# A change to a kernel

A Trainium2 kernel in raw Bass. Each change is traced through the code before it is run; then its result is given, and at the end why.

## The inputs

From the reference program:

~~~python
D_MODEL = 2048
BATCH = 1
SEQ = 256
DEPTH = 2
CHUNK = 64
N_A_LAYERS = DEPTH // 2
N_B_LAYERS = DEPTH - N_A_LAYERS
HG_KDIM = 128
HG_HEADS = D_MODEL // HG_KDIM
HG_VDIM = D_MODEL // HG_HEADS
HG_FDIM = HG_HEADS * HG_KDIM
HG_BLOCK = CHUNK // 4
FOX_HDIM = 128
FOX_HEADS = D_MODEL // FOX_HDIM
Q_BLOCK = 128
FORGET_BIAS_INIT = 2.0
EPS = 1e-6
DEPTH_2 = 1
RNN_WIDTH = D_MODEL
RNN_BLOCKS = 16
CONV_WIDTH = 4
RG_C = 8.0
N_HEADS = 16
HEAD_DIM = D_MODEL // N_HEADS
KV_RANK = 512
IDX_HEADS = 16
IDX_DIM = 64
TOPK_MAX = 256
PEER_HEADS = 8
PEER_KEYS = 128
PEER_EXPERTS = PEER_KEYS * PEER_KEYS
PEER_QDIM = 256
PEER_TOPK = 16
PEER_CHUNK = 128
SPLITS = (RNN_WIDTH, N_HEADS * HEAD_DIM, KV_RANK, IDX_HEADS * IDX_DIM, IDX_DIM, IDX_HEADS, D_MODEL, D_MODEL)
IN_WIDTH = sum(SPLITS)
_drawn_inputs = setup_inputs
def setup_inputs(seed=0):
    out = dict(first_inputs(seed))
    for name, value in second_inputs(seed + 1).items():
        if name != "x":
            out[name + "_2"] = value
    return out
def setup_inputs(seed=0):
    import zlib
    import numpy as np
    out = dict(_drawn_inputs(seed))
    spreads = {}
    factors = {'k_norm_w': 3.372,
     'b_q_norm_w': 3.721,
     'b_out_norm_w': 2.962,
     'rg_ba_2': 19.397,
     'rg_bx_2': 11.483,
     'kv_norm_g_2': 4.129,
     'idx_ln_g_2': 3.333,
     'idx_ln_b_2': 5.631,
     'conv_b_2': 3.027,
     'norm_ffn_g_2': 3.403}
    for name, (base, spread) in spreads.items():
        noise = np.random.default_rng([zlib.crc32(name.encode()), seed]).standard_normal(out[name].shape)
        drawn = base * np.exp(spread * noise) if base else spread * noise
        out[name] = __import__('jax').numpy.asarray(drawn.astype(out[name].dtype))
    for name, factor in factors.items():
        out[name] = (out[name] * factor).astype(out[name].dtype)
    return out
~~~

## The kernel

This version passes the check below. Parts that the changes do not touch are left out, as marked.

~~~python
from contextlib import ExitStack
import concourse.bass as bass
from concourse import mybir
ALU = mybir.AluOpType
ACT = mybir.ActivationFunctionType
AX = mybir.AxisListType
F32 = mybir.dt.float32
F32R = mybir.dt.float32r
F16 = mybir.dt.float16
U32 = mybir.dt.uint32
ds = bass.ds
P = 128
D = 2048
T = 256
KC = D // P
NT = T // P
# ... lines 17 to 27 left out
KV_RANK = 512
RC = KV_RANK // P
IDX_HEADS = 16
IDX_DIM = 64
# ... lines 32 to 38 left out
BJ = 32
BLOCKS = P // BJ
TG = T // BJ
GROUPS = 4
LAST = P // GROUPS
DENSE = T - LAST
TURNS = DENSE // TG
ROWS = SLOTS_PER_TOKEN // GROUPS
ROW_TURNS = {
    "U1": [n for n in range(3, BJ) if n % 2 == 1 or n >= TURNS],
    "V0": [n for n in range(BJ) if n % 4 != 3 and n != 20 or n == 23],
    "U2": [n for n in range(BJ) if n % 2 == 1 or n >= TURNS - 2],
    "V1": [0, 1, 2, 4] + [n for n in range(9, BJ) if n % 4 != 3],
    "U3": [n for n in range(TURNS + 1) if n % 2 == 1 or n >= TURNS],
# ... lines 53 to 72 left out
PRM["idx_g"] = PRM["ckv"] + RC
PRM["idx_b"] = PRM["idx_g"] + 1
NPRM = PRM["idx_b"] + 1
UNITS = {"A": 64, "OA": 16, "FG": 1, "F": 64, "OF": 16, "X": 13, "C": 64, "OC": 16, "Q": 16,
         "U0": 32, "U1": 32, "V0": 32, "U2": 32, "V1": 32, "U3": 32, "V2": 32, "V3": 32}
BASE = {}
_n = 0
for _k, _v in UNITS.items():
    BASE[_k] = _n
# ... lines 82 to 84 left out
PER_PAIR = 8
# ... lines 86 to 89 left out
PAIRED = BLOCKS - 2
SUM_BANKS = {0: (6, 2, 3, 7, 4, 5, 0, 1), 1: (6, 4, 5, 7, 0, 1, 2, 3), 3: (2, 3, 6, 7, 4, 5, 0, 1)}
PAIR_BANKS = ((0, 1, 2, 3), (4, 5, 0, 1))
SUMS = [FH // 2 if q // 2 == PAIRED else FH for q in range(2 * BLOCKS)]
ADDED = [sum(SUMS[:q]) for q in range(2 * BLOCKS + 1)]
BANKS_DONE = [ADDED[q] - q for q in range(2 * BLOCKS + 1)]
NORM_UNIT = {"A": BASE["A"], "F": BASE["FG"], "C": BASE["X"], "Q": BASE["Q"]}
# ... lines 97 to 101 left out
def unit(i, c, per_unit, more):
    return i * (PER_PAIR * per_unit) + (c * per_unit + more)
def program(nc, x_fm, prm_h, f_bias_h, w_in_a, w_out_a, w_fgate, w_kv, w_in_b, w_out_b, w_latent, w_ikey, w_iquery, w_in_c,
            rg_wa, rg_wx, w_uk, w_uv, w_out_c, w_q, keys1, keys2, peer_u, peer_v, peer_u_rows, out):
    ctx = ExitStack()
    with ctx:
        def sb_in(stack, name, shape, dt=F32):
            return stack.enter_context(nc.sbuf_tensor(name, shape, dt))
        def sem(name):
            return ctx.enter_context(nc.semaphore(name))
# ... lines 112 to 133 left out
        pacer = ones[:, :].bitcast(F16)
# ... lines 135 to 151 left out
        kw_fm = sq[:, 1, 0:T]
        sp = sb_in(layers, "sp", [P, 8, KC])
        B = [ctx.enter_context(nc.psum_tensor(f"bank{b}", [P, 512], F32)) for b in range(8)]
        w_loaded = [sem(f"w_loaded{s}") for s in range(RAW)]
        hi_ready = sem("hi_ready")
        lo_ready = sem("lo_ready")
        mm_done = sem("mm_done")
        sp_passed = sem("sp_passed")
        params_in = sem("params_in")
        first_half_in = sem("first_half_in")
        x_in = [sem(f"x_in{c}") for c in range(4)]
        consts_ready = sem("consts_ready")
        decay_step = sem("decay_step")
        x_ready = sem("x_ready")
        x_next_to_last = sem("x_next_to_last")
        sq_ready = sem("sq_ready")
        sq_next_to_last = sem("sq_next_to_last")
        sq_added = sem("sq_added")
        sq_summed = sem("sq_summed")
        first_added = sem("first_added")
        ss_done = sem("ss_done")
        rstd_ready = sem("rstd_ready")
        weighed = sem("weighed")
        uh_ready = sem("uh_ready")
        ul_ready = sem("ul_ready")
        hf_ready = sem("hf_ready")
        hh_ready = sem("hh_ready")
        hl_ready = sem("hl_ready")
        mixed = sem("mixed")
        oh_ready = sem("oh_ready")
        ol_ready = sem("ol_ready")
        def per_stage(stage, names):
            return {n: sem(f"{stage}_{n}") for n in names.split()}
        sA = per_stage("A", "z_scaled fz_read qz_ready vf_ready vt_done v_ready sig_ready gate_read f_ready lv_done at_ready o_done o_read "
                            "osq_ready oss_done ors_ready")
# ... lines 187 to 194 stand in the diff
        sQ = per_stage("Q", "keys_in kt_done kt_ready qp_ready sc_done sc_ready sub_ready gexp_ready slots_step "
# ... lines 196 to 201 stand in the diff
        q_a = sb_in(m, "q_a", [P, W2])
        QL = [sb_in(m, f"QL{n}", [P, W2]) for n in range(LEVELS + 1)]
        KL = [sb_in(m, f"KL{n}", [P, W2]) for n in range(LEVELS + 1)]
        TL = [sb_in(m, f"TL{n}", [P, W2 >> n]) for n in range(LEVELS)]
        lmask = sb_in(m, "lmask", [P, LEVELS, P // 2])
        x = ExitStack()
# ... lines 208 to 288 left out
        crs = sb_in(x, "crs", [P, T])
        kw = sb_in(x, "kw", [P, NT, IDX_DIM + IDX_HEADS])
        kc = sb_in(x, "kc", [P, NT, IDX_DIM])
        kdup = sb_in(x, "kdup", [P, NT, 2, IDX_DIM])
        kst = sb_in(x, "kst", [P, 4, NT])
        kiT = sb_in(x, "kiT", [P, T])
        qi = sb_in(x, "qi", [P, 2, W2])
        relu = sb_in(x, "relu", [P, 4, SC])
        epsv_c = sb_in(x, "epsv_c", [P, T])
# ... lines 298 to 344 left out
        hot_a = [sb_in(m, f"hot_a{n}", [P, TG // 2, P, 2], F16) for n in range(2)]
        hot_b = [sb_in(m, f"hot_b{n}", [P, TG // 2, BJ, 2], F16) for n in range(2)]
        gates_b = [sb_in(m, f"gates_b{n}", [P, TG // 2, 2, BJ, 2], F16) for n in range(2)]
        iota_h = sb_in(m, "iota_h", [P, P, 2], F16)
# ... lines 349 to 354 left out
        slotT = sb_in(m, "slotT", [P, 2, T], F16)
        gT = sb_in(m, "gT", [P, T // 2, 2, 2], F16)
        g_low = [sb_in(m, f"g_low{n}", [P, BJ, TG]) for n in range(2)]
# ... lines 358 to 360 left out
        g_sum = [sb_in(m, f"g_sum{n}", [P, BJ, TG]) for n in range(2)]
# ... lines 362 to 369 left out
        x_turned = sb_in(x, "x_turned", [P, D])
        x.close()
        rows = [sb_in(m, f"rows{n}", [P, D // 2]) for n in range(2)]
        x = ExitStack()
        ident_r = sb_in(x, "ident_r", [P, P], F32R)
        x.close()
# ... lines 376 to 381 stand in the diff
        unscaled = {"A": (uh_a, hl), "F": (kh, kl), "C": (uh_c, ul_c), "Q": (uh_q, ul_q)}
        def col(name, j):
            return prm[:, ds(j + PRM[name], 1)] if not isinstance(j, int) else prm[:, PRM[name] + j:PRM[name] + j + 1]
        def chunk(t, j, n=1):
            return t[:, ds(j, n), :].rearrange("p k t -> p (k t)")
        def first_squares(g):
            return chunk(first_sq, 2 * g, 2)
        def halves(t, h):
            return t.rearrange("p (b two r) -> p b two r", two=2, r=h)
# ... lines 391 to 408 left out
        def over(t, n):
            return t.unsqueeze(2).broadcast_to([P, t.shape[1], n])
        block = ctx.enter_context(nc.Block())
        @block.sync
        def _(eng):
            def load(i, c, src):
                if past_zero(unit(i, c, 2, 2 - 2 * RAW)):
                    eng.wait_ge(mm_done, unit(i, c, 2, 2 - 2 * RAW))
                    eng.sem_inc(sp_passed, 1)
                if c != 0 or not isinstance(i, int):
                    eng.dma_start(raw[:, c % RAW, :], src).then_inc(w_loaded[c % RAW], 16)
            def one(w, n):
                return w[ds(n, 1)].rearrange("o p n -> p (o n)")
            def pairs(stage, sources, more=None):
                def body(i):
                    for r, (w, at) in enumerate(sources):
                        for j in range(2):
                            load(i, BASE[stage] + 2 * r + j, one(w, i * 2 + (at + j)))
# ... lines 427 to 431 left out
            def row(stage, w, n, first=0):
                for c in range(n):
                    load(0, BASE[stage] + first + c, one(w, c))
# ... lines 435 to 437 left out
            first = one(w_in_a, HEADS)
# ... lines 439 to 450 left out
            row("X", w_latent, RC)
            row("X", w_ikey, 1, RC)
            row("X", w_iquery, PEER_HEADS, RC + 1)
            def small(i):
                if past_zero(i * 2):
                    eng.wait_ge(sC["kv_done"], i * 2)
                    eng.sem_inc(sp_passed, 1)
                else:
                    eng.wait_ge(mm_done, 2 * (BASE["X"] + RC))
# ... lines 460 to 462 left out
                for dst, src in ((wa, rg_wa), (wx, rg_wx)):
                    eng.dma_start(dst[:, :, :], src[ds(i * 2, 2)].rearrange("n c d -> c n d")).then_inc(sC["small_in"], 16)
            pairs("C", [(w_in_c, 0), (w_in_c, HEADS), (w_in_c, 2 * HEADS), (w_in_c, 3 * HEADS)], small)
            row("OC", w_out_c, KC)
            eng.wait_ge(mixed, MIX_AT["C"] + PAIRS)
# ... lines 468 to 479 stand in the diff
            eng.wait_ge(sQ["stored"], 16 * 4)
        @block.gpsimd
        def _(eng):
            eng.memset(ones[:, :], 1.0)
            eng.memset(eps[:, :], EPS)
# ... lines 485 to 517 left out
            v_rows = peer_v.rearrange("u p (j d) -> (u p j) d", j=2)
            def tokens_in(f):
                for q in range(GROUPS):
                    eng.dma_start(x_half[q * LAST:(q + 1) * LAST, :], x_rows[:, f * D // 2:(f + 1) * D // 2]).then_inc(sQ["x_in"], 16)
            def add_dots(b, n):
                z = acts[b % 2][:, n, :]
                eng.wait_ge(sQ["z_step"], 2 * (b * BJ + n) + 1)
                eng.tensor_tensor(z, z_parts[:, n % 2, 0:DENSE], z_parts[:, n % 2, DENSE:2 * DENSE], ALU.add).then_inc(sQ["z_step"], 1)
            def fetch_row(n):
                if n >= 4 * ROWS:
                    return
                if n >= 2:
                    eng.wait_ge(sQ["row_taken"], n - 1)
                kind, r = n // ROWS, n % ROWS
                eng.indirect_dma_start(out=rows[n % 2][:, :], out_offset=None, in_=peer_u_rows if kind < 2 else v_rows,
                                       in_offset=bass.IndirectOffsetOnAxis(ap=row_of[:, kind, r:r + 1], axis=0)).then_inc(row_in[n % 2], 16)
                if n == ROWS + 1:
                    tokens_in(1)
            for name, b in PEER_ORDER:
                for n in range(BJ):
                    if name == "U":
                        add_dots(b, n)
                    if (name, b, n) == ("U", 0, X_ROWS_AT):
                        eng.wait_ge(sQ["x_kept"], PER_PAIR)
                        eng.dma_start(x_rows, x_turned[0:LAST, :]).then_inc(sQ["x_out"], 16)
                    if (name, b, n) == ("U", 0, X_ROWS_AT + 3):
                        eng.wait_ge(sQ["x_out"], 16)
                        tokens_in(0)
                    if (name, b, n) == ("U", 1, 1):
                        eng.wait_ge(sQ["slots_step"], 4)
# ... lines 548 to 552 left out
        def _(eng):
# ... lines 554 to 740 left out
            def f_scores(i):
                eng.wait_ge(s["kn_ready"], i + 1)
# ... lines 743 to 756 left out
            def f_body(i, first):
                if past_zero(i):
                    eng.wait_ge(s["kn_ready"], i)
# ... lines 760 to 782 left out
                eng.wait_ge(s["krs_ready"], i + 1)
# ... lines 784 to 792 left out
            eng.wait_ge(s["ones_ready"], 1)
            pair_loop(f_body)
            out_projection("OF", "F", "C", 3, {(0, 6): (f_values,), (1, 4): (f_norm,)})
            s = sX
            u = BASE["X"]
            first_unscaled("C", u, latent_bank(0))
# ... lines 799 to 812 stand in the diff
                    n = 4 * g + q
                    if past_zero(n - 3):
                        eng.wait_ge(sX["relu_ready"], n - 3)
                    pr = slice(IDX_DIM * (q % 2), IDX_DIM * (q % 2 + 1))
                    for t in range(NT):
                        a = (q // 2) * T + t * P
                        last = eng.matmul(B[4 + n % 4][:, t * P:t * P + (t + 1) * P], qi[pr, g % 2, a:a + P], kiT[pr, 0:(t + 1) * P],
                                          start=True, stop=True)
                    last.then_inc(sX["rel_done"], 1)
            for g in range(4):
                bank = 3 if g % 2 == 0 else 2
                if past_zero(g - 1):
                    eng.wait_ge(s["qi_ready"], g - 1)
# ... lines 826 to 837 stand in the diff
            eng.wait_ge(sX["ckv_ready"], 1)
            def last_index_scores():
                index_scores(3)
                pace(B[1])
            def c_transpose(i):
                eng.wait_ge(s["p_ready"], i + 1)
# ... lines 844 to 848 left out
            def c_body(i, first):
# ... lines 850 to 858 left out
                if first:
                    eng.wait_ge(sX["relu_ready"], IDX_HEADS)
# ... lines 861 to 870 left out
                if first:
                    eng.wait_ge(sX["ckv_low"], 1)
# ... lines 873 to 910 left out
            s = sQ
# ... lines 912 to 914 left out
            last.then_inc(s["kt_done"], 1)
            def key_scores(g):
                eng.wait_ge(s["qp_ready"], g + 1)
                if g == 0:
                    eng.wait_ge(s["kt_ready"], 1)
# ... lines 920 to 926 left out
            for g in range(PEER_HEADS):
# ... lines 928 to 930 left out
                for j in range(2):
# ... lines 932 to 934 left out
                    elif g < 2:
                        product(0, c, outs[j], uh_q, ul_q, None, None, g == 0)
                    else:
                        product(0, c, outs[j], hh, hl, (hl_ready, SPLIT_AT["Q"]) if g == 2 and j == 0 else None, None, j == 0)
                if g >= 1:
                    key_scores(g - 1)
            key_scores(PEER_HEADS - 1)
# ... lines 942 to 947 stand in the diff
                    last = eng.matmul(B[6 + c % 2][:, 2 * t * BJ:2 * (t + 1) * BJ], hot_a[c % 2][:, t // 2, :, t % 2],
                                      gates_b[c % 2][:, t // 2, :, :, t % 2].rearrange("p g b -> p (g b)"), start=True, stop=True)
                last.then_inc(s["g_done"], 1)
            def turn_tokens(c):
                if c == 0:
                    eng.wait_ge(hl_ready, SPLIT_AT["Q"] + FH)
# ... lines 954 to 967 left out
            def dots(b, i, c):
                n = i * PER_PAIR + (b * BJ + c)
# ... lines 970 to 972 left out
                c += BASE[f"U{b}"]
# ... lines 974 to 983 left out
            def slots_of_tokens():
                eng.wait_ge(s["x_kept"], PER_PAIR)
# ... lines 986 to 991 left out
            def u_block(b):
                def body(i):
                    for c in range(PER_PAIR):
# ... lines 995 to 997 left out
                        if b >= 1 and not (isinstance(i, int) and i * PER_PAIR + c >= TURNS):
# ... lines 999 to 1004 left out
                        if b == 0 and isinstance(i, int) and i > 0 and c == PER_PAIR - 3:
                            slots_of_tokens()
                body(0)
                with eng.Fori(1, BJ // PER_PAIR - 1) as i:
                    body(i)
                body(BJ // PER_PAIR - 1)
# ... lines 1011 to 1028 left out
            def v_block(b):
                def bank_is_free(f, m):
# ... lines 1031 to 1033 left out
                    elif b == BLOCKS - 1:
# ... lines 1035 to 1042 left out
                def half(f):
                    q = 2 * b + f
                    ends = b == BLOCKS - 1 and f == 1
                    for c in range(BJ // 2 - 2 if ends else BJ // 2):
                        k0_ = BASE[f"V{b}"] + f * BJ // 2 + c
# ... lines 1048 to 1066 left out
                def last_units_by_bank(q):
                    def one(c, m):
                        for j in range(2):
                            last = wide_products(B[SUM_BANKS[b][m]], BASE[f"V{b}"] + BJ // 2 + c, c, j, m, False, c == BJ // 2 - 1 and j == 1)
                        if c == BJ // 2 - 1 and m < FH - 1:
                            last.then_inc(s["bank_done"], 1)
                        return last
                    eng.wait_ge(s["al_ready"], (q + 1) * (BJ // 2) - 1)
                    eng.wait_ge(lo_ready, 2 * ALL_UNITS - 2)
                    for m in range(FH // 2):
                        one(BJ // 2 - 2, m)
                    eng.wait_ge(s["al_ready"], (q + 1) * (BJ // 2))
                    eng.wait_ge(lo_ready, 2 * ALL_UNITS)
                    for m in range(FH // 2):
                        one(BJ // 2 - 1, m)
                    for m in range(FH // 2, FH):
# ... lines 1083 to 1085 left out
                        one(BJ // 2 - 2, m)
                        last = one(BJ // 2 - 1, m)
# ... lines 1088 to 1090 left out
            def paired_v_block(b):
                for f in range(2):
                    q = 2 * b + f
                    for c in range(BJ // 2):
                        k0_ = BASE[f"V{b}"] + f * BJ // 2 + c
                        if f * BJ // 2 + c < TURNS:
# ... lines 1097 to 1101 left out
                        for j in range(2):
                            eng.wait_ge(lo_ready, 2 * k0_ + j + 1)
                            first, final = c == 0 and j == 0, c == BJ // 2 - 1 and j == 1
                            for n in range(FH // 2):
                                if first and f == 0 and n == 0:
                                    eng.wait_ge(s["x_added"], ADDED[q])
                                if first and f == 1 and n == 0:
                                    eng.wait_ge(s["z_step"], 2 * BLOCKS * BJ)
# ... lines 1110 to 1133 left out
        def _(eng):
            def rsqrt(out, src, scale, bias=eps):
                if bias is None:
                    eng.activation(out, src, ACT.Ln, scale=scale)
                else:
                    eng.activation(out, src, ACT.Ln, bias=bias[0:out.shape[0], 0:1], scale=scale)
                eng.drain()
                return eng.activation(out, out, ACT.Exp, scale=-0.5)
            def high_half_part(c, half):
                eng.activation(high_half(c, half), raw_half(c, half), ACT.Copy).then_inc(hi_ready, 1)
            def high_part(i, c):
                eng.wait_ge(w_loaded[c % RAW], i * (PER_PAIR // RAW * 16) + (c // RAW + 1) * 16)
# ... lines 1146 to 1171 left out
            def unscaled_high(name, g):
                eng.wait_ge(weighed, 8 * NORM_AT[name] + g - 7)
                eng.activation(chunk(unscaled[name][0], 2 * g, 2), chunk(oT, 2 * g, 2), ACT.Copy).then_inc(uh_ready, 1)
            def stream_norm(name, between=None):
# ... lines 1176 to 1179 left out
                for g in range(KC // 2):
                    eng.wait_ge(hf_ready, SPLIT_AT[name] + g + 1)
                    eng.activation(chunk(hh, 2 * g, 2), chunk(oT, 2 * g, 2), ACT.Copy).then_inc(hh_ready, 1)
# ... lines 1183 to 1188 left out
            def outputs_high(name, first, count, units=64):
                for c in range(first, first + count):
                    eng.wait_ge(mm_done, 2 * (BASE[name] + units) - (1 if 2 * c < FH else 0))
                    eng.wait_ge(mixed, MIX_AT[name] + c + 1)
                    eng.activation(chunk(hh, 2 * c, 2), chunk(oT, 2 * c, 2), ACT.Copy).then_inc(oh_ready, 1)
# ... lines 1194 to 1234 left out
            def keep_values(s, i):
                eng.activation(vf[:, :, :].rearrange("p j t -> p (j t)"), B[2][:, :], ACT.Copy).then_inc(s["vf_ready"], 1)
            def keep_values_tok(s, i, v):
# ... lines 1238 to 1240 left out
                eng.activation(v[:, :, :].rearrange("p t g -> p (t g)"), B[2][:, :], ACT.Copy).then_inc(s["v_ready"], 1)
            s = sA
            def a_body(i, first):
# ... lines 1244 to 1259 left out
                else:
                    eng.wait_ge(mm_done, after("A", i, 3))
                    eng.wait_ge(s["lv_done"], i)
                    eng.activation(q_a[:, :], B[1][:, :], ACT.Copy).then_inc(s["qz_ready"], 1)
# ... lines 1264 to 1281 left out
            def a_rstd(i):
# ... lines 1283 to 1285 left out
                rsqrt(ors_a[:, :], B[5][:, :], 1.0 / P).then_inc(s["ors_ready"], 1)
# ... lines 1287 to 1297 left out
            eng.activation(ones_r[:, :], ones[:, :], ACT.Copy).then_inc(s["ones_ready"], 1)
            def split_square(squares, bank, last_sum, n):
# ... lines 1300 to 1303 left out
                eng.activation(sum_h[:, :], squares[:, :], ACT.Copy).then_inc(s["sum_high"], 1)
# ... lines 1305 to 1322 left out
            def copy_probs(s, i, probT):
                if past_zero(i):
                    eng.wait_ge(s["o_done"], i)
                for j in range(2):
                    eng.wait_ge(s["pt_done"], i * 2 + j + 1)
                    last = eng.activation(probT[:, j, :], B[6 + j][:, 0:SC], ACT.Copy)
# ... lines 1329 to 1332 left out
            def f_rstd_out(i):
# ... lines 1334 to 1336 left out
                rsqrt(ors_f[:, :], B[6][:, :], 1.0 / P).then_inc(s["ors_ready"], 1)
            def f_body(i, first, last=False):
# ... lines 1339 to 1346 left out
                if first:
                    eng.wait_ge(s["rtok_step"], 1)
                    eng.activation(rtok[:, :], B[7][:, 0:NT * P].rearrange("p (t q) -> p t q", t=NT)[:, :, 0], ACT.Copy).then_inc(s["rtok_step"], 1)
                eng.wait_ge(s["kvar_ready"], i + 1)
                rsqrt(krs[:, :], krs[:, :], 1.0 / P, None).then_inc(s["krs_ready"], 1)
# ... lines 1352 to 1357 left out
                rsqrt(qrs[:, :], B[4][:, :], 1.0 / P).then_inc(s["qrs_ready"], 1)
# ... lines 1359 to 1374 left out
                for t in range(NT):
                    last = eng.activation(v_f[:, t, :], B[2][:, t * G:(t + 1) * G], ACT.Copy, scale=rtok[:, t:t + 1])
# ... lines 1377 to 1384 left out
            stream_norm("C")
            s = sX
            u = BASE["X"]
            for n in range(2):
                eng.wait_ge(mm_done, 2 * (u + 2 + n + 1))
                for c in (n, n + 2):
# ... lines 1391 to 1411 stand in the diff
                for q in range(4):
                    n = 4 * g + q
                    eng.wait_ge(s["rel_done"], n + 1)
                    if past_zero(n - 3):
                        eng.wait_ge(s["relu_used"], n - 3)
                    eng.activation(relu[:, n % 4, :], B[4 + n % 4][:, 0:SC], ACT.Relu).then_inc(s["relu_ready"], 1)
            for g in range(4):
# ... lines 1419 to 1421 left out
                eng.activation(qi[:, g % 2, :], B[3 if g % 2 == 0 else 2][:, :], ACT.Copy,
                               scale=float(IDX_DIM) ** -0.5).then_inc(s["qi_ready"], 1)
# ... lines 1424 to 1427 left out
            def c_body(i, first, final=False):
# ... lines 1429 to 1433 left out
                eng.activation(uk_h[:, :, :, :], uk[:, :, :, :], ACT.Copy).then_inc(s["kvw_high"], 1)
                eng.activation(uv_h[:, :, :, :], uv[:, :, :, :], ACT.Copy).then_inc(s["kvw_high"], 1)
# ... lines 1436 to 1439 left out
                for n, b in enumerate(("ba", "bx")):
                    for j in range(2):
                        last = eng.activation(rg[:, n, j, :], B[4 + n][:, j * T:(j + 1) * T], ACT.Sigmoid,
                                              bias=col(b, i * 2 + j))
# ... lines 1444 to 1448 left out
                eng.activation(qT_c[:, :, :].rearrange("p h t -> p (h t)"), B[1][:, :], ACT.Copy,
# ... lines 1450 to 1456 left out
                eng.activation(kT_c[:, :, :].rearrange("p h t -> p (h t)"), B[4][:, :], ACT.Copy).then_inc(s["kT_ready"], 1)
# ... lines 1458 to 1460 left out
                eng.activation(v_c[:, :, :].rearrange("p t g -> p (t g)"), B[5][:, :], ACT.Copy).then_inc(s["v_ready"], 1)
# ... lines 1462 to 1481 left out
            s = sQ
            eng.wait_ge(s["kt_done"], 1)
            eng.activation(keysT[:, :, :].rearrange("p n k -> p (n k)"), B[6][:, 0:2 * P], ACT.Copy).then_inc(s["kt_ready"], 1)
            stream_norm("Q")
            def evacuate(g):
                if g > 0:
                    high_part(0, BASE["Q"] + 2 * g + 3)
                if g >= 2:
# ... lines 1490 to 1492 left out
                    eng.activation(qp[:, g % 2, :, :].rearrange("p n t -> p (n t)"), query_bank(g, 0)[:, :], ACT.Copy).then_inc(s["qp_ready"], 1)
                if g > 0:
                    high_part(0, BASE["Q"] + 2 * g + 4)
            def keep_scores(g):
                eng.wait_ge(s["sc_done"], g + 1)
                eng.activation(S12[:, :, g, :], B[4 + g % 2][:, :].rearrange("p (t n) -> p t n", t=NT), ACT.Copy).then_inc(s["sc_ready"], 1)
# ... lines 1499 to 1507 left out
            def keep_low_gates(b, i, c):
                n = i * PER_PAIR + (b * TURNS + c)
                eng.wait_ge(s["g_done"], n + 1)
                if past_zero(n - 1):
                    eng.wait_ge(s["gated"], n - 1)
                eng.activation(g_low[c % 2][:, :, :], gate_sums(c, 1), ACT.Copy, scale=1.0 / G_SCALE).then_inc(s["g_low_ready"], 1)
            def keep_tokens(c):
                eng.activation(x_turned[0:LAST, 2 * c * P:2 * (c + 1) * P], B[6 + c % 2][0:LAST, 0:2 * P],
                               ACT.Copy).then_inc(s["x_kept"], 1)
            def gelus(b, i):
                for c in range(PER_PAIR):
                    last_turn = isinstance(i, int) and i > 0
                    if b >= 1 and not (last_turn and (c == PER_PAIR - 1 or i * PER_PAIR + c >= TURNS)):
                        keep_low_gates(b - 1, i, c)
                    if last_turn and c == PER_PAIR - 1 and b >= 1:
                        eng.wait_ge(s["gated"], b * TURNS)
                        act_high(b - 1, 0, 0)
                    eng.wait_ge(mm_done, unit(i, BASE[f"U{b}"] + c, 2, 2))
                    z = acts[b % 2][:, ds(i * PER_PAIR + c, 1), :].rearrange("p o t -> p (o t)")
                    eng.activation(z_parts[:, c % 2, :], B[DOT_BANK[b] + c % 2][:, 0:2 * DENSE], ACT.Copy).then_inc(s["z_step"], 1)
                    if b >= 1 and last_turn and c == PER_PAIR - 2 and i * PER_PAIR + c + 1 < TURNS:
                        keep_low_gates(b - 1, i, c + 1)
                    high_part(i, BASE[f"U{b}"] + c + 3)
# ... lines 1531 to 1533 left out
                    eng.wait_ge(s["z_step"], (i * PER_PAIR + (b * BJ + c + 1)) * 2)
# ... lines 1535 to 1538 left out
            def act_high(b, f, c):
                eng.wait_ge(mm_done, unit(f * 2, BASE[f"V{b}"] + c, 2, -2))
                eng.activation(ah[c % 2][:, 0:2, :], acts[b % 2][:, 2 * c:2 * c + 2, :], ACT.Copy).then_inc(s["ah_ready"], 1)
            def final_squares(f, pairs_):
                for n in pairs_:
                    g = f * FH // 2 + n
                    eng.wait_ge(s["x_added"], ADDED[2 * BLOCKS - 2 + f] + (2 * n + 2 if f == 0 else max(2 * n + 2, FH - 3)))
                    eng.activation(xsq[:, g, :], chunk(xT, 2 * g, 2), ACT.Square).then_inc(s["xsq_ready"], 1)
                    if g < KC // 2 - 1:
                        eng.drain()
                        for c in (2 * g, 2 * g + 1):
                            last = eng.activation(xT[:, c, :], xT[:, c, :], ACT.Copy, scale=col("fin", c))
                        last.then_inc(s["y_weighed"], 1)
            def v_highs(b):
                act_high(b, 0, 1)
                for n in range(BJ):
                    if b == BLOCKS - 2 and n < TURNS:
# ... lines 1556 to 1561 left out
                    if b == BLOCKS - 2 and n == BJ - 1:
                        eng.wait_ge(s["gated"], BLOCKS * TURNS)
                        act_high(b + 1, 0, 0)
                    if b < BLOCKS - 1 or n < BJ - 3:
                        high_part(0, BASE[f"V{b}"] + n + 3)
                    if b == BLOCKS - 1 and BJ // 2 + 4 <= n < BJ // 2 + 4 + FH // 2:
                        final_squares(0, [n - BJ // 2 - 4])
            for name, b in PEER_ORDER:
                if name == "U":
                    gelus(b, 0)
                    with eng.Fori(1, BJ // PER_PAIR - 1) as i:
# ... lines 1573 to 1579 left out
            eng.activation(rstd[:, :], B[SUM_BANKS[BLOCKS - 1][1]][:, 0:T], ACT.Sqrt, bias=eps[:, 0:1], scale=1.0 / D).then_inc(s["last_norm_step"], 1)
# ... lines 1581 to 1584 left out
        def _(eng):
# ... lines 1586 to 1792 left out
            def a_masks(i, first, end):
                if first == 0:
# ... lines 1795 to 1797 left out
                    eng.tensor_tensor(AT[:, :, :], B[4][:, :].rearrange("p (n t) -> p n t", n=2 * NT),
                                      ident[:, :].unsqueeze(1).broadcast_to([P, 2 * NT, P]), ALU.mult)
                    eng.tensor_copy(AToff[:, :, :], B[3][:, T:2 * T].rearrange("p (j t) -> p j t", j=2))
                    eng.drain()
                for l in range(first, end):
# ... lines 1803 to 1809 left out
                    dst = AT[:, :, :].rearrange("p n (b two r) -> p n b two r", two=2, r=h)[:, :, :, 1, :]
# ... lines 1811 to 1817 left out
            def first_normed(g):
                eng.tensor_tensor(oT[:, 2 * g:2 * g + 2, :], xT[:, 2 * g:2 * g + 2, :],
                                  rstd[:, :].unsqueeze(1).broadcast_to([P, 2, T]), ALU.mult).then_inc(hf_ready, 1)
# ... lines 1821 to 1890 left out
            eng.tensor_tensor_scan(out=fz[2], data0=ones[0:FG_ROWS, 0:1].broadcast_to([FG_ROWS, T]), data1=fz[0],
# ... lines 1892 to 1896 left out
            def softmax_maxima(s, i, prob, nmax, mask):
# ... lines 1898 to 1903 left out
                for j in range(2):
                    for t in range(NT):
                        last = eng.tensor_reduce(nmax[:, 2 * j + t:2 * j + t + 1], prob[:, j, t * P:t * P + (t + 1) * P],
                                                 AX.X, ALU.max, negate=True)
# ... lines 1908 to 1917 left out
            def f_body(i, first, final=False):
# ... lines 1919 to 1930 left out
                eng.tensor_tensor(krs[:, :].rearrange("p (j t) -> p j t", j=2), B[4][:, :].rearrange("p (j t) -> p j t", j=2),
                                  epsv_f[:, :].unsqueeze(1).broadcast_to([P, 2, T]), ALU.add).then_inc(s["kvar_ready"], 1)
                low_part(i, u + 5)
                eng.wait_ge(s["krs_ready"], i + 1)
                eng.scalar_tensor_tensor(out=kT_f[:, :, :].rearrange("p h t -> p (h t)"), in0=B[0][:, :],
                                         scalar=col("k_norm", 0), in1=krs[:, :], op0=ALU.mult, op1=ALU.mult).then_inc(s["kn_ready"], 1)
# ... lines 1937 to 1953 left out
            sum_low(3 * PAIRS, osq_l, osq_f)
            gated_out(s, PAIRS - 1, 5, ors_f, on_f, gate_f, "b_onorm", "F")
            outputs_low("F", PAIRS - 1, 1)
            add_to_stream("OF", "C", "mix")
            stream_norm("C")
            s = sX
# ... lines 1960 to 1968 stand in the diff
            eng.tensor_scalar(kst[:, 3, :], kst[:, 0, :], -1.0 / IDX_DIM, None, ALU.mult)
            eng.drain()
# ... lines 1971 to 1994 stand in the diff
                for c in lows_at.get(n, ()):
                    low_part(0, u + c)
                eng.wait_ge(s["relu_ready"], n + 1)
                eng.drain()
                for t in range(NT):
                    a = slice(t * P, t * P + (t + 1) * P)
                    last = eng.scalar_tensor_tensor(out=iscore[:, a], in0=relu[:, n % 4, a], scalar=kw[:, t, IDX_DIM + n:IDX_DIM + n + 1],
                                                    in1=iscore[:, a], op0=ALU.mult, op1=ALU.add)
                last.then_inc(s["relu_used"], 1)
# ... lines 2004 to 2032 left out
            def c_body(i, first, final=False):
# ... lines 2034 to 2042 left out
                for j in range(2):
                    eng.tensor_scalar(xc[:, j, :], B[0][:, j * T:(j + 1) * T], col("cw3", i * 2 + j), col("cb", i * 2 + j),
                                      ALU.mult, ALU.add)
                for d in (1, 2, 3):
                    eng.drain()
                    for j in range(2):
                        last = eng.scalar_tensor_tensor(out=xc[:, j, d:T], in0=B[0][:, j * T:(j + 1) * T - d],
                                                        scalar=col(f"cw{3 - d}", i * 2 + j), in1=xc[:, j, d:T],
# ... lines 2051 to 2094 left out
            s = sQ
            def scale_queries(g):
# ... lines 2097 to 2100 left out
                else:
                    last = eng.tensor_tensor(qp[:, 1, :, :], query_bank(1, 0)[:, :].rearrange("p (n t) -> p n t", n=2),
                                             rstd[:, :].unsqueeze(1).broadcast_to([P, 2, T]), ALU.mult)
# ... lines 2104 to 2132 left out
            def route(h):
# ... lines 2134 to 2142 left out
                vtops = vtop[:, :, :].rearrange("p (t two) k -> p t two k", two=2)
                kt_ = [P, NT, PEER_TOPK, PEER_TOPK]
                eng.tensor_tensor(cand[:, :, :].rearrange("p t (a b) -> p t a b", a=PEER_TOPK), vtops[:, :, 0].unsqueeze(3).broadcast_to(kt_),
                                  vtops[:, :, 1].unsqueeze(2).broadcast_to(kt_), ALU.add)
# ... lines 2147 to 2155 left out
                eng.tensor_tensor(onehot[:, :], cabf[:, :, :, :].rearrange("p t n k -> p (t n) k").unsqueeze(3).broadcast_to(k4),
                                  iota[:, 0:PEER_TOPK].unsqueeze(1).unsqueeze(1).broadcast_to(k4), ALU.is_equal)
                low()
                eng.drain()
                eng.tensor_tensor(onehot[:, :], onehot[:, :], itopf[:, :, :].unsqueeze(2).broadcast_to(k4), ALU.mult)
                eng.drain()
                eng.tensor_reduce(place[:, :, :, h * PEER_TOPK:(h + 1) * PEER_TOPK].rearrange("p t n k -> p (t n) k"), onehot[:, :],
                                  AX.X, ALU.add)
                eng.drain()
            kt = [P, PEER_HEADS, PEER_TOPK]
            def gate_distances():
# ... lines 2167 to 2169 left out
                for tile in range(NT):
                    eng.tensor_tensor(tops[:, tile], tops[:, tile], gsum[:, tile, :].unsqueeze(2).broadcast_to(kt),
                                      ALU.subtract).then_inc(s["sub_ready"], 1)
            def gate_shares():
                eng.wait_ge(s["gexp_ready"], NT)
                for tile in range(NT):
                    eng.tensor_reduce(gsum[:, tile, :], tops[:, tile], AX.X, ALU.add)
# ... lines 2177 to 2179 left out
                for tile in range(NT):
                    eng.tensor_tensor(tops[:, tile], tops[:, tile], gsum[:, tile, :].unsqueeze(2).broadcast_to(kt), ALU.mult)
                eng.drain().then_inc(s["slots_step"], 1)
            def hot_rows(b, i, c):
                n = i * PER_PAIR + (b * TURNS + c)
                if past_zero(n - 1):
                    eng.wait_ge(s["g_done"], n - 1)
                tt = ds(i * (PER_PAIR * TG) + c * TG, TG)
                ka, kb = [P, TG // 2, P, 2], [P, TG // 2, BJ, 2]
# ... lines 2189 to 2196 stand in the diff
                eng.tensor_tensor(gates_b[c % 2][:, :, :, :, :], hot_b[c % 2][:, :, :, :].unsqueeze(2).broadcast_to(k),
                                  gT[:, pairs_, :, :].unsqueeze(3).broadcast_to(k), ALU.mult).then_inc(s["pairs_ready"], 1)
            def gate(b, i, c, after=None):
                n = i * PER_PAIR + (b * TURNS + c)
                eng.wait_ge(s["g_low_ready"], n + 1)
                part = acts[b % 2][:, :, ds(i * (PER_PAIR * TG) + c * TG, TG)]
# ... lines 2203 to 2221 left out
            def row_numbers():
                key1, key2 = row_keys[:, 0, :], row_keys[:, 1, :]
                eng.tensor_reduce(token_of[:, :], ident[:, :].rearrange("p (q t) -> p t q", q=GROUPS), AX.X, ALU.add)
# ... lines 2225 to 2244 left out
            def take_row(stage, n):
# ... lines 2246 to 2248 left out
                kind, r = g // ROWS, g % ROWS
                row = rows[g % 2]
                eng.wait_ge(row_in[g % 2], 16 * (g // 2 + 1))
                if kind < 2:
                    if r == 0:
                        eng.wait_ge(s["x_in"], 16 * GROUPS * (kind + 1))
                    last = eng.scalar_tensor_tensor(out=row[:, :], in0=row[:, :], scalar=1.0, in1=x_half[:, :], op0=ALU.mult, op1=ALU.mult,
                                                    accum_out=row_dot[:, kind, r:r + 1])
                elif r == 0:
# ... lines 2258 to 2263 left out
                if kind >= 2 and r == ROWS - 1:
# ... lines 2265 to 2276 left out
            def gate_turns(b):
                eng.wait_ge(s["z_read"], (b + 1) * BJ)
                for n in range(BJ):
                    u = BASE[f"U{b + 1}"] + n + 2
# ... lines 2281 to 2283 left out
                    if n < TURNS:
                        gate(b, 0, n, (b, 0, n + 2) if n + 2 < TURNS else (b + 1, 0, n + 2 - TURNS))
                    low_half(0, u, 1)
                    take_row(f"U{b + 1}", n)
            def add_experts(b, f, first=0, end=None):
                q = 2 * b + f
                if b == PAIRED:
# ... lines 2291 to 2301 left out
            def bank_done(b, f, n):
# ... lines 2303 to 2305 left out
                else:
                    eng.wait_ge(mm_done, unit(f * 2, BASE[f"V{b}"] + BJ // 2 - 1, 2, 2))
# ... lines 2308 to 2311 left out
            def v_turns(b):
                gating = b == BLOCKS - 2
                if gating:
                    eng.wait_ge(s["z_read"], BLOCKS * BJ)
                for n in range(BJ):
                    more = b < BLOCKS - 1 or n < BJ - 2
                    u = BASE[f"V{b}"] + n + 2
                    if n + 1 < BJ:
                        act_low(b, (n + 1) // (BJ // 2), (n + 1) % (BJ // 2))
                    if not gating and (n == BJ // 2 - 1 or n == BJ - 1 and b < BLOCKS - 1):
# ... lines 2322 to 2328 left out
                    if gating and n < TURNS:
                        gate(b + 1, 0, n, (b + 1, 0, n + 2) if n + 2 < TURNS else None)
# ... lines 2331 to 2340 left out
                    take_row(f"V{b}", n)
                    if b == BLOCKS - 1 and BJ - 6 <= n < BJ - 3:
# ... lines 2343 to 2351 left out
            eng.tensor_copy(iota_h[:, :, :], iota[:, :].unsqueeze(2).broadcast_to([P, P, 2]))
# ... lines 2353 to 2446 left out
~~~

## The check

Each version is built for the chip and then run in the instruction-level simulator with its race detector on. The run must end, and the outputs must be finite and agree with the reference within bounds. A version can fail by a data race, a semaphore race, a deadlock, NaN or inf, wrong values, a read of memory that it has not written, or a refusal by the build. The simulator fills memory that was never written with NaN and refuses most reads of bytes that still belong to an earlier tile.

## Change 1, to the kernel above

~~~diff
--- before.py
+++ after.py
@@ -187,8 +187,8 @@
         sF = per_stage("F", "ones_ready sum_high sum_low forget_step rtok_step kss_done kvar_ready krs_ready kn_ready "
                             "qss_done qrs_ready qn_ready vf_ready vt_done v_ready sig_ready gate_read sel_ready s_done "
                             "nmax_ready e_done p_ready pt_done pt_ready o_done o_read oss_done ors_ready")
-        sX = per_stage("X", "csq_ready css_done cvar_ready crs_ready ckv_ready ckv_high ckv_low kwf_ready kwt_done kw_ready kc_ready krs_ready "
-                            "kn_ready kt_done kt_ready qi_ready rel_done relu_ready relu_used")
+        sX = per_stage("X", "css_step ckv_ready ckv_high ckv_low kw_step "
+                            " qi_ready rel_done relu_ready relu_used")
         sC = per_stage("C", "small_in kvw_high kvw_low xr_read xc_ready rg_done ri_read la_ready ex_ready prod_ready root_ready q_ready "
                             "kv_done kT_ready v_ready rsig_ready asig_ready mix_ready s_done nmax_ready e_done "
                             "p_ready pt_done pt_ready o_done o_read")
@@ -196,6 +196,8 @@
                             "x_turned x_kept x_out x_in row_taken row_acts_step row_sums_step z_step z_read pairs_ready g_done g_low_ready gated ah_ready al_ready bank_done x_added "
                             "xsq_ready last_norm_step y_weighed y_ready stored")
         row_in = [sem(f"row_in{n}") for n in range(2)]
+        hot_stored = [sem(f"hot_stored{n}") for n in range(2)]
+        hot_in = [sem(f"hot_in{n}") for n in range(2)]
         m = ExitStack()
         f0 = sb_in(m, "f0", [P, W2])
         k0 = sb_in(m, "k0", [P, W2])
@@ -376,6 +378,7 @@
         x_half = sb_in(m, "x_half", [P, D // 2])
         row_sum = x_half
         m.close()
+        hot_rows_of = nc.dram_tensor("hot_rows_of", (TURNS, P, TG * P), F16, kind="Internal").ap()
         x_rows = nc.dram_tensor("x_rows", (LAST, D), F32, kind="Internal").ap()
         xsq = act[:, :, :].rearrange("p k n -> p (k n)")[:, 0:KC * T].rearrange("p (g n) -> p g n", g=KC // 2)
         hd = hh[:, :, 0:DENSE]
@@ -468,12 +471,38 @@
             for n, k_ in enumerate((keys1, keys2)):
                 eng.dma_start(keys[:, n, :], k_).then_inc(sQ["keys_in"], 16)
             row("Q", w_q, KC)
+            def hot_tile(n):
+                return hot_a[n % 2][:, :, :, :].rearrange("p a k two -> p (a k two)")
+            def store_hot(n):
+                eng.wait_ge(sQ["pairs_ready"], n + 1)
+                eng.sem_inc(sp_passed, 1)
+                eng.dma_start(hot_rows_of[n], hot_tile(n)).then_inc(hot_stored[n % 2], 16)
+            def load_hot(b, n):
+                if (b, n) == (1, 0):
+                    for k in range(2):
+                        eng.wait_ge(hot_stored[k], 16 * (TURNS // 2))
+                eng.wait_ge(sQ["g_done"], b * TURNS + n - 1)
+                eng.sem_inc(sp_passed, 1)
+                eng.dma_start(hot_tile(n), hot_rows_of[n]).then_inc(hot_in[n % 2], 16)
+            def block_with_hot(name, table, b):
+                last = BLOCKS - 1 if name == "V" else b - 1
+                for n in range(BJ):
+                    load(n // PER_PAIR, BASE[f"{name}{b}"] + n % PER_PAIR, one(table, b * BJ + n))
+                    if 2 <= n < TURNS + 2 and last == 0:
+                        store_hot(n - 2)
+                    elif 4 <= n < TURNS + 2:
+                        load_hot(last, n - 2)
+                    elif TURNS + 2 <= n < TURNS + 4 and last < BLOCKS - 1:
+                        load_hot(last + 1, n - 2 - TURNS)
             def block_of(name, table, b):
                 with eng.Fori(0, BJ // PER_PAIR) as i:
                     for c in range(PER_PAIR):
                         load(i, BASE[f"{name}{b}"] + c, one(table, i * PER_PAIR + (b * BJ + c)))
             for name, b in PEER_ORDER:
-                block_of(name, peer_u if name == "U" else peer_v, b)
+                if name == "U" and b > 0 or (name, b) == ("V", PAIRED):
+                    block_with_hot(name, peer_u if name == "U" else peer_v, b)
+                else:
+                    block_of(name, peer_u if name == "U" else peer_v, b)
             for g in (0, 2):
                 eng.wait_ge(sQ["y_ready"], g + 1)
                 eng.dma_start(out[:, 4 * g:4 * g + 4, :], xT[:, 4 * g:4 * g + 4, :]).then_inc(sQ["stored"], 16)
@@ -799,14 +828,14 @@
             for c in range(1, RC):
                 product(0, u + c, latent_bank(c), uh_c, ul_c, None, None, c == 1)
             product(0, u + RC, B[2][:, 0:T], hh, hl, (hl_ready, SPLIT_AT["C"]))
-            eng.wait_ge(s["csq_ready"], 1)
+            eng.wait_ge(s["css_step"], 1)
             for c in range(RC):
                 last = eng.matmul(B[4][:, 0:T], ones[:, :], csq[:, c, :], start=(c == 0), stop=(c == RC - 1))
-            last.then_inc(s["css_done"], 1)
-            eng.wait_ge(s["kwf_ready"], 1)
+            last.then_inc(s["css_step"], 1)
+            eng.wait_ge(s["kw_step"], 1)
             for t in range(NT):
                 last = eng.transpose(B[5][:, t * P:(t + 1) * P], kw_fm[:, t * P:(t + 1) * P], ident[:, :])
-            last.then_inc(s["kwt_done"], 1)
+            last.then_inc(s["kw_step"], 1)
             def index_scores(g):
                 eng.wait_ge(sX["qi_ready"], g + 1)
                 for q in range(4):
@@ -826,12 +855,12 @@
                 for j in range(2):
                     product(0, u + RC + 1 + 2 * g + j, B[bank][:, j * T:(j + 1) * T], hh, hl, None, None, j == 0)
                 if g == 0:
-                    eng.wait_ge(s["kn_ready"], 1)
+                    eng.wait_ge(s["kw_step"], 6)
                     for t in range(NT):
                         last = eng.transpose(B[5][:, t * P:(t + 1) * P], kdup[:, t].rearrange("p a d -> p (a d)"), ident[:, :])
-                    last.then_inc(s["kt_done"], 1)
+                    last.then_inc(s["kw_step"], 1)
                 if g == 1:
-                    eng.wait_ge(s["kt_ready"], 1)
+                    eng.wait_ge(s["kw_step"], 8)
                 if g >= 1:
                     index_scores(g - 1)
             s = sC
@@ -942,6 +971,8 @@
             def spread(b, i, c):
                 n = i * PER_PAIR + (b * TURNS + c)
                 eng.wait_ge(s["pairs_ready"], n + 1)
+                if b > 0:
+                    eng.wait_ge(hot_in[c % 2], i * (16 * PER_PAIR // 2) + 16 * (((b - 1) * TURNS + c) // 2 + 1))
                 if past_zero(n - 1):
                     eng.wait_ge(s["gated"], n - 1)
                 for t in range(TG):
@@ -1391,21 +1422,21 @@
                     last = eng.activation(csq[:, c, :], latent_bank(c), ACT.Square)
                 if n == 0:
                     high_part(0, u + 5)
-            last.then_inc(s["csq_ready"], 1)
+            last.then_inc(s["css_step"], 1)
             high_part(0, u + 6)
             eng.wait_ge(mm_done, 2 * (u + RC + 1))
-            eng.activation(kw_fm, B[2][:, 0:T], ACT.Copy).then_inc(s["kwf_ready"], 1)
+            eng.activation(kw_fm, B[2][:, 0:T], ACT.Copy).then_inc(s["kw_step"], 1)
             high_part(0, u + 7)
-            eng.wait_ge(s["kwt_done"], 1)
+            eng.wait_ge(s["kw_step"], 2)
             eng.activation(kw[:, :, :], B[5][:, 0:NT * P].rearrange("p (t n) -> p t n", t=NT)[:, :, 0:IDX_DIM + IDX_HEADS],
-                           ACT.Copy).then_inc(s["kw_ready"], 1)
-            eng.wait_ge(s["cvar_ready"], 1)
-            rsqrt(crs[:, :], crs[:, :], 1.0 / KV_RANK, None).then_inc(s["crs_ready"], 1)
-            eng.wait_ge(s["kc_ready"], 1)
+                           ACT.Copy).then_inc(s["kw_step"], 1)
+            eng.wait_ge(s["css_step"], 3)
+            rsqrt(crs[:, :], crs[:, :], 1.0 / KV_RANK, None).then_inc(s["css_step"], 1)
+            eng.wait_ge(s["kw_step"], 4)
             for t in range(NT):
                 eng.activation(kdup[:, t, 0, :], kc[:, t, :], ACT.Square, accum_out=kst[:, 1, t:t + 1])
             eng.drain()
-            rsqrt(kst[:, 2, :], kst[:, 1, :], 1.0 / IDX_DIM).then_inc(s["krs_ready"], 1)
+            rsqrt(kst[:, 2, :], kst[:, 1, :], 1.0 / IDX_DIM).then_inc(s["kw_step"], 1)
             eng.wait_ge(s["ckv_ready"], 1)
             eng.activation(ckv_h[:, :, :], ckvT[:, :, :], ACT.Copy).then_inc(s["ckv_high"], 1)
             def index_relu(g):
@@ -1960,9 +1991,9 @@
             u = BASE["X"]
             for c in range(5, 7):
                 low_part(0, u + c)
-            eng.wait_ge(s["css_done"], 1)
-            eng.tensor_tensor(crs[:, :], B[4][:, 0:T], epsv_c[:, :], ALU.add).then_inc(s["cvar_ready"], 1)
-            eng.wait_ge(s["kw_ready"], 1)
+            eng.wait_ge(s["css_step"], 2)
+            eng.tensor_tensor(crs[:, :], B[4][:, 0:T], epsv_c[:, :], ALU.add).then_inc(s["css_step"], 1)
+            eng.wait_ge(s["kw_step"], 3)
             for t in range(NT):
                 eng.tensor_reduce(kst[:, 0, t:t + 1], kw[:, t, 0:IDX_DIM], AX.X, ALU.add)
             eng.drain()
@@ -1971,24 +2002,24 @@
             for t in range(NT):
                 eng.tensor_scalar(kc[:, t, :], kw[:, t, 0:IDX_DIM], kst[:, 3, t:t + 1], None, ALU.add)
                 eng.tensor_scalar(kw[:, t, IDX_DIM:], kw[:, t, IDX_DIM:], float(IDX_HEADS) ** -0.5, None, ALU.mult)
-            eng.drain().then_inc(s["kc_ready"], 1)
+            eng.drain().then_inc(s["kw_step"], 1)
             low_part(0, u + 7)
-            eng.wait_ge(s["crs_ready"], 1)
+            eng.wait_ge(s["css_step"], 4)
             for c in range(RC):
                 last = eng.scalar_tensor_tensor(out=ckvT[:, c, :], in0=latent_bank(c),
                                                 scalar=col("ckv", c), in1=crs[:, :], op0=ALU.mult, op1=ALU.mult)
             last.then_inc(s["ckv_ready"], 1)
-            eng.wait_ge(s["krs_ready"], 1)
+            eng.wait_ge(s["kw_step"], 5)
             for t in range(NT):
                 for a in range(2):
                     last = eng.tensor_scalar(kdup[:, t, a, :], kc[:, t, :], kst[:, 2, t:t + 1], None, ALU.mult)
-            last.then_inc(s["kn_ready"], 1)
+            last.then_inc(s["kw_step"], 1)
             eng.memset(iscore[:, :], 0.0)
             low_part(0, u + 8)
             eng.wait_ge(s["ckv_high"], 1)
             eng.tensor_tensor(ckv_l[:, :, :], ckvT[:, :, :], ckv_h[:, :, :].bitcast(F32), ALU.subtract).then_inc(s["ckv_low"], 1)
-            eng.wait_ge(s["kt_done"], 1)
-            eng.tensor_scalar(kiT[:, :], B[5][:, 0:T], col("idx_g", 0), col("idx_b", 0), ALU.mult, ALU.add).then_inc(s["kt_ready"], 1)
+            eng.wait_ge(s["kw_step"], 7)
+            eng.tensor_scalar(kiT[:, :], B[5][:, 0:T], col("idx_g", 0), col("idx_b", 0), ALU.mult, ALU.add).then_inc(s["kw_step"], 1)
             low_part(0, u + 9)
             lows_at = {0: (10, 11), 4: (12, 13), 8: (14,), 12: (15,)}
             for n in range(IDX_HEADS):
@@ -2189,8 +2220,11 @@
                 token_pairs = slotT[:, :, tt].rearrange("p n (a two) -> p n a two", two=2)
                 eng.tensor_tensor(hot_b[c % 2][:, :, :, :], iota_h[:, b * BJ:(b + 1) * BJ, :].unsqueeze(1).broadcast_to(kb),
                                   token_pairs[:, 1].unsqueeze(2).broadcast_to(kb), ALU.is_equal)
-                eng.tensor_tensor(hot_a[c % 2][:, :, :, :], iota_h[:, :, :].unsqueeze(1).broadcast_to(ka),
-                                  token_pairs[:, 0].unsqueeze(2).broadcast_to(ka), ALU.is_equal)
+                if b == 0:
+                    if n > 1:
+                        eng.wait_ge(hot_stored[c % 2], 16 * (n // 2))
+                    eng.tensor_tensor(hot_a[c % 2][:, :, :, :], iota_h[:, :, :].unsqueeze(1).broadcast_to(ka),
+                                      token_pairs[:, 0].unsqueeze(2).broadcast_to(ka), ALU.is_equal)
             def gate_rows(b, i, c):
                 pairs_ = ds(i * (PER_PAIR * TG // 2) + c * (TG // 2), TG // 2)
                 k = [P, TG // 2, 2, BJ, 2]
~~~

### Trace

1. Hunks in order.
 - sX names: twelve semaphores become `css_step` and `kw_step`.
 - New semaphores: `hot_stored[0..1]`, `hot_in[0..1]`.
 - New DRAM tensor `hot_rows_of`, (28, 128, 1024) F16.
 - Sync queue: `store_hot`, `load_hot`, `block_with_hot`, used for U1, U2, U3, V2.
 - PE, stage X: waits and increments renamed (banks B4, B5).
 - PE `spread`: extra wait on `hot_in[c % 2]` for b > 0.
 - ACT and DVE, stage X: renamed waits and increments (`csq`, `kw_fm`, `kw`, `crs`, `kst`, `kdup`, `kiT`).
 - DVE `hot_rows`: `hot_a` is computed only for b == 0, after a wait on `hot_stored`.

2. Constants: TG = 256/32 = 8, LAST = 32, DENSE = 224, TURNS = 28, BLOCKS = 4, PAIRED = 2. `hot_a[n]` is [128, 4, 128, 2], or 1024 F16 per partition; `TG * P` = 1024. Shapes and dtypes of both DMAs agree, without a cast. SBUF does not grow. Semaphores: minus 12, plus 2, plus 4, so six fewer.

3. Can `css_step` be met by the wrong increment? ACT `csq` makes 1 (only `last` after both n). PE waits 1, makes 2. DVE waits 2, makes 3. ACT waits 3, `rsqrt` makes 4. DVE waits 4. Each incrementer has waited for the previous value, so each value has one source.

4. `kw_step`: ACT `kw_fm` makes 1; PE waits 1, makes 2; ACT waits 2, writes `kw`, makes 3; DVE waits 3, its drain makes 4; ACT waits 4, `rsqrt(kst...)` makes 5; DVE waits 5, `kdup` makes 6; PE at g == 0 waits 6, makes 7; DVE waits 7, `kiT` makes 8; PE at g == 1 waits 8. Again one chain, with increments on the same producing instructions as before. B4 is read by DVE before its step-8 increment, and `index_scores` writes B4 after 8, so that order stays.

5. Does an old name remain? Every printed use is renamed. Left-out lines cannot be checked for one.

6. Sync schedule by hand. U1 has last = 0: n = 2..29 stores 0..27; n = 30, 31 calls `load_hot(1, 0)` and `(1, 1)`. U2 has last = 1: n = 2, 3 nothing; n = 4..29 loads (1, 2)..(1, 27); n = 30, 31 loads (2, 0), (2, 1). U3 likewise up to (3, 1). V2 has last = 3: loads (3, 2)..(3, 27), and n = 30, 31 stop at `last < BLOCKS - 1`. Each turn of blocks 1 to 3 is loaded exactly once, in order.

7. Unrolled weight loads: `load(n // PER_PAIR, BASE + n % PER_PAIR, one(table, b * BJ + n))` gives the same `unit(...)`, slot and source as `block_of` with i = n // 8. BASE is nonzero, so the DMA is not skipped. Weight semaphores count as before.

8. Is the stored data right? `hot_a` comes from `iota_h` and `slotT[:, 0, tt]`, and `tt` depends on i and c but not b. The tile for local turn n is the same in every block, and `hot_rows_of[n]` is indexed by local turn. Parity: 28 is even, so c % 2 and n % 2 agree in all blocks.

9. Store against the DVE writes. `store_hot(n)` waits `pairs_ready` n + 1, an increment on the DVE after that turn's `hot_a` write, the signal PE also uses. Overwrite at n waits `hot_stored[c % 2] >= 16 * (n // 2)`: n = 2 needs 16 (store 0); n = 3 needs 16 (store 1); n = 14 needs 112, stores 0..12 being 7; n = 27 needs 208, stores 1..25 being 13. All exact.

10. Can two DMAs share one semaphore in flight? The Trainium skill's DMA page warns that completions can mix then. Store n + 2 needs `pairs_ready` n + 3, which follows the DVE wait for store n in full. On `hot_in`, load N + 2 waits `g_done` covering matmul N, whose `spread` waited for load N in full. Each semaphore has one DMA in flight.

11. Load against older users. `load_hot(1, 0)` waits 16 * 14 = 224 on both `hot_stored` (all 28 stores) and `g_done` 27, so matmul 26 is done. `(1, 1)` waits 28, matmul 27. `(1, 2)` waits 29, matmul (1, 0). `(2, 0)` waits 55, matmul (1, 26). `(3, 27)` waits 84 + 26 = 110, matmul index 109 = block 3 turn 25, completion count 110. That closes the read-before-overwrite hazard and, transitively, the write-after-write. DRAM reads follow all stores through 224, which is the completion wait the DMA page demands.

12. `spread` waits: b = 1, turn 0: 16 * 1. Turn 13 as i = 1, c = 5: 64 + 16 * (5 // 2 + 1) = 112; odd loads 1..13 are 7, so 112. b = 3, turn 27 as i = 2, c = 11: 128 + 16 * (67 // 2 + 1) = 128 + 544 = 672 = 42 * 16, against 3 * 14 loads. Exact.

13. Deadlock through the in-order sync queue? At U1 step n weight n is issued before `store_hot(n - 2)`. Pair n - 2 is made in DVE turn n - 4, before the second `low_half` of unit n - 2, and needs `g_low_ready` of n - 4. ACT reaches that after `high_part` of unit n - 2. No weight beyond n is needed. In turn n DVE waits for store n, issued at sync step n + 2 after weight n + 2 waits for unit n + 2 - RAW. RAW is left out, but ACT's `high_part(c + 3)` after unit c needs at least 4 slots to progress, making that unit n - 2 or earlier, whose low parts came at turn n - 4. First trip: step 2 needs U0 units only, and DVE turn 0 waits for U0's end. No cycle.

14. Loads: at U2 step n, `load_hot(1, n - 2)` needs spread n - 4, with weight n already issued; PE needs only weights up to about n - 4 and DVE pairs from turn n - 6. V2 has the same distances. `(1, 0)` at step 30 needs spread 26. No cycle either.

15. Neighbours of the removed operation: for b > 0 `hot_a`'s compare no longer stands between the write of `hot_b` and its read in `gates_b`. The Vector page of the Trainium skill says a same-engine read-after-write needs a semaphore, an intervening operation or similar. The lines of `gate` between the two calls are left out, so whether a drain stands there stays open. `hot_b` itself is still protected by `g_done` n - 1.

16. `sp_passed` gets more increments. No printed line waits on it, and the left-out lines cannot be checked. `n // 2` is applied to Python integers in the printed calls, where i is 0.

17. Weighing: every printed count matches, and both merged semaphores are strict chains. The riskiest new access is the load of `hot_a[0]` at (1, 0), closed by `eng.wait_ge(hot_stored[k], 16 * (TURNS // 2))` and `eng.wait_ge(sQ["g_done"], b * TURNS + n - 1)`. What remains is the unseen drain of step 15 and any unseen old name. The forecast is a pass.

Verdict before the run: it passes the check (chance of passing: 87 in 100).

### Result

The version passed the check. It also gave the right result on a Trainium2 chip.

## Why change 1 passed

A near version failed with a data race:

~~~text
RaceCondition: Single-core race (core 0)
READ(hot_a0) without proper synchronization with prior op WRITE(hot_a0) that updates hot_in0 to 32, but this READ only waited on hot_in0 >= 16. The prior op is SDMA packets on HWDGE queue of SP (qSPDynamicHW) engines 0,1,2,3,4,5,6,7,8,9,10,11,12,13,14,15 (#456 on engine 0).
Prior Instruction I-1047 :  SP DMACopy out=[dt.float16@hot_a0_set:[[1024, 128], [1, 1024]]] in=[dt.float16@hot_rows_of_set:[[1024, 128], [1, 1024]]] queue=qSPDynamicHW mode=Copy oob_is_err=True cce_op=AluOpType.bypass single_packet=False ant_dge_precooked=True  update:S[hot_in0]+=16
[cut]
~~~

From that version to this one:

~~~diff
--- before.py
+++ after.py
@@ -491,5 +491,5 @@
                     if 2 <= n < TURNS + 2 and last == 0:
                         store_hot(n - 2)
-                    elif 2 <= n < TURNS + 2:
+                    elif 4 <= n < TURNS + 2:
                         load_hot(last, n - 2)
                     elif TURNS + 2 <= n < TURNS + 4 and last < BLOCKS - 1:
~~~

`hot_in` counts completed loads, so `spread` is safe only if every turn of blocks 1 to 3 is loaded once. The easiest break is the seam between blocks: turns 0 and 1 of the next block are already fetched at n = 30 and 31 by `load_hot(last + 1, n - 2 - TURNS)`. `elif 4 <= n < TURNS + 2:` therefore starts U2, U3 and V2 at turn 2.

With `2 <= n`, U2 at n = 2 calls `load_hot(1, 0)` again. Its waits, 224 on both `hot_stored` and `g_done` at 28 + 0 - 1 = 27, were already met by the first call, so nothing holds it behind the matmuls of (1, 0). Those wait only for 16 * (0 // 2 + 1) = 16. The second DMA brings `hot_in0` to 32 while PE reads `hot_a0`. The message says exactly this: a write "that updates hot_in0 to 32", a read that "only waited on hot_in0 >= 16". That the read is PE's is likely, since the reading instruction is cut.

In the passing version load N + 2 waits through `g_done` for matmul N. The deciding rule, from the message and the code's counts, is that a reader must be ordered with every write of the bytes that it reads. The Trainium skill's DMA page adds that two DMAs in flight on one semaphore can fill each other's count.

The trace in hindsight. Step 6 decided it: it walked U2 with "n = 2, 3 nothing" and found each turn loaded exactly once, which is the point where the near version differs. Steps 10 to 12 then closed order and counts; 27, 29, 55, 110, 112 and 672 recount correctly. Step 13 rests on the left-out `RAW`: its "needs at least 4 slots" is not derived from printed waits, and the pass settles the deadlock doubt. Steps 5, 15 and 16 left open an old name, a drain between `hot_b` and `gates_b`, and a waiter on `sp_passed`. The build and simulator settle the first and last. For step 15, the checker found no race and the chip run gave the right result, though the lines stay unseen.

To carry over. When a change prefetches the first tiles of the next block at the end of the current one, walk the seam and confirm that each tile is loaded exactly once. An extra load finds its reuse wait already met and shifts every later count on that DMA semaphore.
